# Re-timed kernel start, gate sigmoids interleaved with the up-projections, and a reordered final feed-forward and layer-norm tail

A Trainium2 kernel in Tile, reviewed for correctness before it was run.

## The reference

~~~python
import math
import jax, jax.numpy as jnp
from jax import lax
import numpy as np
D_MODEL = 1024
BATCH = 1
SEQ = 256
DEPTH = 2
CHUNK = 64
Q_BLOCK = 128
HEAD_DIM = 64
HEADS_FOX = 6
HEADS_SB = 5
HEADS_DSA = 5
IDX_HEADS = 8
IDX_DIM = 64
DSA_TOPK_MAX = 256
D_FF = 4 * D_MODEL
PLE_DIM = 256
ROPE_THETA = 10000.0
LN_EPS = 1e-5
N_BRANCH = 3
NEG = -1e30
DEEPNORM_ALPHA = (2 * DEPTH) ** 0.25
DEEPNORM_BETA = (8 * DEPTH) ** -0.25
W_FOX = HEADS_FOX * HEAD_DIM
W_SB = HEADS_SB * HEAD_DIM
W_DSA = HEADS_DSA * HEAD_DIM
IN_SPLITS = (W_FOX, W_FOX, W_FOX, HEADS_FOX,
             W_SB, W_SB, W_SB,
             W_DSA, HEAD_DIM, HEAD_DIM,
             IDX_HEADS * IDX_DIM, IDX_DIM, IDX_HEADS,
             N_BRANCH * D_MODEL)
C_IN = sum(IN_SPLITS)
kernel_name = 'hybrid_fox_stickbreak_dsa_deepnorm_block'
def split_cols(h):
    out = []
    o = 0
    for w in IN_SPLITS:
        out.append(h[..., o:o + w])
        o += w
    return out
def layer_norm(x, g, b):
    xf = x.astype(jnp.float32)
    mu = jnp.mean(xf, axis=-1, keepdims=True)
    var = jnp.mean(jnp.square(xf - mu), axis=-1, keepdims=True)
    y = (xf - mu) * lax.rsqrt(var + LN_EPS) * g.astype(jnp.float32) + b.astype(jnp.float32)
    return y.astype(x.dtype)
def rope(x, pos):
    half = x.shape[-1] // 2
    inv = ROPE_THETA ** (-jnp.arange(half, dtype=jnp.float32) / half)
    ang = pos.astype(jnp.float32)[:, None] * inv[None, :]
    cos = jnp.cos(ang)[None, :, None, :].astype(x.dtype)
    sin = jnp.sin(ang)[None, :, None, :].astype(x.dtype)
    x1, x2 = x[..., :half], x[..., half:]
    return jnp.concatenate([x1 * cos - x2 * sin, x2 * cos + x1 * sin], axis=-1)
def to_blocks(a):
    b, s = a.shape[:2]
    return jnp.moveaxis(a.reshape(b, s // Q_BLOCK, Q_BLOCK, *a.shape[2:]), 1, 0)
def from_blocks(a):
    nb, b, qb = a.shape[:3]
    return jnp.moveaxis(a, 0, 1).reshape(b, nb * qb, *a.shape[3:])
def fox_attention(q, k, v, log_f):
    b, s, h, dh = q.shape
    c = jnp.cumsum(log_f, axis=1)
    c_k = jnp.transpose(c, (0, 2, 1))[:, :, None, :]
    kpos = jnp.arange(s)
    scale = dh ** -0.5
    def block(args):
        qb, cb, bi = args
        qpos = bi * Q_BLOCK + jnp.arange(Q_BLOCK)
        logits = jnp.einsum('bqhd,bkhd->bhqk', qb, k).astype(jnp.float32) * scale
        logits = logits + jnp.transpose(cb, (0, 2, 1))[..., None] - c_k
        causal = kpos[None, :] <= qpos[:, None]
        logits = jnp.where(causal, logits, NEG)
        w = jax.nn.softmax(logits, axis=-1)
        return jnp.einsum('bhqk,bkhd->bqhd', w.astype(v.dtype), v)
    out = lax.map(block, (to_blocks(q), to_blocks(c), jnp.arange(s // Q_BLOCK)))
    return from_blocks(out).reshape(b, s, h * dh)
def stick_breaking_attention(q, k, v):
    b, s, h, dh = q.shape
    kpos = jnp.arange(s)
    scale = dh ** -0.5
    def block(args):
        qb, bi = args
        qpos = bi * Q_BLOCK + jnp.arange(Q_BLOCK)
        z = jnp.einsum('bqhd,bkhd->bhqk', qb, k).astype(jnp.float32) * scale
        strict = kpos[None, :] < qpos[:, None]
        log_not = jnp.where(strict, jax.nn.log_sigmoid(-z), 0.0)
        after = lax.cumsum(log_not, axis=3, reverse=True) - log_not
        a = jnp.where(strict, jnp.exp(jax.nn.log_sigmoid(z) + after), 0.0)
        return jnp.einsum('bhqk,bkhd->bqhd', a.astype(v.dtype), v)
    out = lax.map(block, (to_blocks(q), jnp.arange(s // Q_BLOCK)))
    return from_blocks(out).reshape(b, s, h * dh)
def dsa_attention(q, k, v, iq, ik, iw):
    b, s, h, dh = q.shape
    n_sel = min(DSA_TOPK_MAX, s // 4)
    kchunk = jnp.arange(s) // CHUNK
    bidx = jnp.arange(b)[:, None, None]
    scale = dh ** -0.5
    def block(args):
        qb, iqb, iwb, bi = args
        qchunk = (bi * Q_BLOCK + jnp.arange(Q_BLOCK)) // CHUNK
        admiss = kchunk[None, :] <= qchunk[:, None]
        idx_logits = jnp.einsum('bqhd,bkd->bqhk', iqb, ik).astype(jnp.float32)
        score = jnp.einsum('bqh,bqhk->bqk', iwb.astype(jnp.float32), jax.nn.relu(idx_logits))
        score = jnp.where(admiss[None], score, NEG)
        _, sel = lax.top_k(score, n_sel)
        sel_ok = (sel // CHUNK) <= qchunk[None, :, None]
        ks = k[bidx, sel]
        vs = v[bidx, sel]
        logits = jnp.einsum('bqhd,bqnd->bhqn', qb, ks).astype(jnp.float32) * scale
        logits = jnp.where(sel_ok[:, None], logits, NEG)
        w = jax.nn.softmax(logits, axis=-1)
        return jnp.einsum('bhqn,bqnd->bqhd', w.astype(vs.dtype), vs)
    out = lax.map(block, (to_blocks(q), to_blocks(iq), to_blocks(iw), jnp.arange(s // Q_BLOCK)))
    return from_blocks(out).reshape(b, s, h * dh)
def setup_inputs(seed: int = 0) -> dict:
    key = jax.random.key(seed)
    ks = jax.random.split(key, 20)
    n = jax.random.normal
    f32 = jnp.float32
    L = DEPTH
    bt = DEEPNORM_BETA
    return {
        'x': n(ks[0], (BATCH, SEQ, D_MODEL), f32),
        'p': n(ks[1], (DEPTH, BATCH, SEQ, PLE_DIM), f32),
        'w_in': n(ks[2], (L, D_MODEL, C_IN), f32) * D_MODEL ** -0.5,
        'b_forget': 2.0 + 0.5 * n(ks[3], (L, HEADS_FOX), f32),
        'w_up_fox': n(ks[4], (L, W_FOX, D_MODEL), f32) * W_FOX ** -0.5 * bt,
        'w_up_sb': n(ks[5], (L, W_SB, D_MODEL), f32) * W_SB ** -0.5 * bt,
        'w_up_dsa': n(ks[6], (L, W_DSA, D_MODEL), f32) * W_DSA ** -0.5 * bt,
        'w_out': n(ks[7], (L, D_MODEL, D_MODEL), f32) * D_MODEL ** -0.5 * bt,
        'ln1_g': 1.0 + 0.05 * n(ks[8], (L, D_MODEL), f32),
        'ln1_b': 0.02 * n(ks[9], (L, D_MODEL), f32),
        'w_ff_in': n(ks[10], (L, D_MODEL, D_FF), f32) * D_MODEL ** -0.5,
        'w_ff_out': n(ks[11], (L, D_FF, D_MODEL), f32) * D_FF ** -0.5 * bt,
        'w_ple': n(ks[12], (L, PLE_DIM, D_MODEL), f32) * PLE_DIM ** -0.5 * bt,
        'w_ple_gate': n(ks[13], (L, D_MODEL, D_MODEL), f32) * D_MODEL ** -0.5,
        'ln2_g': 1.0 + 0.05 * n(ks[14], (L, D_MODEL), f32),
        'ln2_b': 0.02 * n(ks[15], (L, D_MODEL), f32),
    }
def reference(x, p, w_in, b_forget, w_up_fox, w_up_sb, w_up_dsa, w_out, ln1_g, ln1_b,
              w_ff_in, w_ff_out, w_ple, w_ple_gate, ln2_g, ln2_b):
    b, s, _ = x.shape
    pos = jnp.arange(s)
    for i in range(DEPTH):
        h = x @ w_in[i]
        (fq, fk, fv, ff_logit, sq, sk, sv, dq, dk, dv, iq, ik, iw, g) = split_cols(h)
        fq = fq.reshape(b, s, HEADS_FOX, HEAD_DIM)
        fk = fk.reshape(b, s, HEADS_FOX, HEAD_DIM)
        fv = fv.reshape(b, s, HEADS_FOX, HEAD_DIM)
        log_f = jax.nn.log_sigmoid(ff_logit.astype(jnp.float32) + b_forget[i].astype(jnp.float32))
        o_fox = fox_attention(fq, fk, fv, log_f)
        o_sb = stick_breaking_attention(sq.reshape(b, s, HEADS_SB, HEAD_DIM),
                                        sk.reshape(b, s, HEADS_SB, HEAD_DIM),
                                        sv.reshape(b, s, HEADS_SB, HEAD_DIM))
        dq = rope(dq.reshape(b, s, HEADS_DSA, HEAD_DIM), pos)
        dk = rope(dk[:, :, None, :], pos)[:, :, 0, :]
        iq = rope(iq.reshape(b, s, IDX_HEADS, IDX_DIM), pos)
        ik = rope(ik[:, :, None, :], pos)[:, :, 0, :]
        o_dsa = dsa_attention(dq, dk, dv, iq, ik, iw)
        gates = jax.nn.sigmoid(g.reshape(b, s, N_BRANCH, D_MODEL))
        merged = (gates[:, :, 0] * (o_fox @ w_up_fox[i])
                  + gates[:, :, 1] * (o_sb @ w_up_sb[i])
                  + gates[:, :, 2] * (o_dsa @ w_up_dsa[i]))
        x = layer_norm(DEEPNORM_ALPHA * x + merged @ w_out[i], ln1_g[i], ln1_b[i])
        ffn = jnp.square(jax.nn.relu(x @ w_ff_in[i])) @ w_ff_out[i]
        ple = jax.nn.sigmoid(x @ w_ple_gate[i]) * (p[i] @ w_ple[i])
        x = layer_norm(DEEPNORM_ALPHA * x + ffn + ple, ln2_g[i], ln2_b[i])
    return x
_drawn_inputs = setup_inputs
def setup_inputs(seed=0):
    import zlib
    import numpy as np
    out = dict(_drawn_inputs(seed))
    spreads = {}
    factors = {'b_forget': 98.576}
    for name, (base, spread) in spreads.items():
        noise = np.random.default_rng([zlib.crc32(name.encode()), seed]).standard_normal(out[name].shape)
        drawn = base * np.exp(spread * noise) if base else spread * noise
        out[name] = __import__('jax').numpy.asarray(drawn.astype(out[name].dtype))
    for name, factor in factors.items():
        out[name] = (out[name] * factor).astype(out[name].dtype)
    return out
~~~

## The kernel before

This version passed the check below.

Parts that the change does not touch are left out, as marked.

~~~python
from contextlib import ExitStack
import numpy as np
import concourse.bass as bass
import concourse.tile as tile
from concourse import mybir
from concourse._compat import with_exitstack
from concourse.masks import make_identity
F32 = mybir.dt.float32
F32R = mybir.dt.float32r
AF = mybir.ActivationFunctionType
ALU = mybir.AluOpType
AX = mybir.AxisListType
P = 128
DM = 1024
T = 256
L = 2
KB = DM // P
HD = 64
H_FOX, H_SB, H_DSA, H_IDX = 6, 5, 5, 8
TOPK = 64
DFF = 4096
PLE = 256
EPS = 1e-5
BIG = 1e30
TAKEN = -3e38
PRODUCTS = ['fv', 'fox', 'iq1', 'iq2', 'dsa', 'sb', 'sv', 'g1', 'g2', 'g3', 'g4', 'g5']
JOBS = [('decay', 4), ('fox0', 2), ('fox2', 2), ('fox4', 1), ('idxT', 1), ('idx0', 3), ('idx1', 0), ('dsaT', 2), ('sb0', 2), ('sb2', 2), ('dsa0', 0), ('sb4', 2), ('dsa1', 1), ('dsa3', 4)]
PACE = 550
FLIGHT = 6
WR = 5
WARM = 9
WH = 5
T1K = 22
T15 = 2
T2K = 22
T3K = 7
ALPHA = (2 * L) ** 0.25
SCALE = HD ** -0.5
O_FQ, O_FK, O_FV, O_FF = 0, 384, 768, 1152
O_SQ, O_SK, O_SV = 1158, 1478, 1798
O_DQ, O_DK, O_DV = 2118, 2438, 2502
O_IQ, O_IK, O_IW, O_G = 2566, 3078, 3142, 3150
@with_exitstack
def hybrid_trunk(ctx, tc, x, p, w_in, b_forget, w_up_fox, w_up_sb, w_up_dsa, w_out,
# ... lines 45 to 47 left out
    cst = ctx.enter_context(tc.tile_pool(name="cst", bufs=1))
    wp = ctx.enter_context(tc.tile_pool(name="wp", bufs=1))
    act = ctx.enter_context(tc.tile_pool(name="act", bufs=1))
    psp = ctx.enter_context(tc.tile_pool(name="psp", bufs=4, space=bass.MemoryType.PSUM))
# ... lines 52 to 55 left out
    def ps():
        return psp.tile([P, 512], F32, tag="ps", name=nm("ps"), bufs=4)
    def pg():
        return psp.tile([P, 512], F32, tag="pg", name=nm("pg"), bufs=4)
    def t1k(dt=F32R):
        return act.tile([P, 256], dt, tag="t1k", name=nm("t1k"), bufs=T1K)
    def t2k(dt=F32R):
        return act.tile([P, 512], dt, tag="t2k", name=nm("t2k"), bufs=T2K)
    def t15(dt=F32R):
        return act.tile([P, 384], dt, tag="t15", name=nm("t15"), bufs=T15)
    def rope_parts(nh):
        if nh == 1:
            ab = act.tile([P, 2 * HD], F32, tag="t05", name=nm("t05"), bufs=2)
            return [ab[:, i * HD:(i + 1) * HD].rearrange("p (h d) -> p h d", d=HD) for i in range(2)]
        return [t15(F32)[:, :nh * HD].rearrange("p (h d) -> p h d", d=HD) for _ in range(2)]
    def t16k(dt=F32R):
        return act.tile([P, 4096], dt, tag="t16k", name=nm("t16k"), bufs=2)
    def small(w, dt=F32):
        return act.tile([P, w], dt, tag="small", name=nm("small"), bufs=24)
    def load_p(l):
        pn = act.tile([P, 2, PLE], F32, tag="t2k", name=nm("pn"), bufs=T2K)
        nc.sync.dma_start(pn, p[l, 0].rearrange("(t p) n -> p t n", p=P))
        return pn
    def wload(srcs, nk, n):
        raw = wp.tile([P, nk, n], F32, tag="wr", name=nm("wr"), bufs=WR)
        for sl, s in srcs:
            nc.sync.dma_start(raw[sl], s)
        return raw
    ALLP = slice(0, P)
    def wrows(w, l, k0, nk, c0, n):
        return [(ALLP, w[l, k0 * P:(k0 + nk) * P, c0:c0 + n].rearrange("(k p) n -> p k n", p=P))]
    nc.scalar.preload_act_table_set("natural_log_exp_and_others")
    lfh = cst.tile([P, 2, P], F32R, name="lfh")
    lfl = cst.tile([P, 2, P], F32R, name="lfl")
    nc.vector.memset(lfh.bitcast(F32), 0.0)
    nc.vector.memset(lfl.bitcast(F32), 0.0)
    ident = cst.tile([P, P], F32, name="ident")
    make_identity(nc, ident)
    p0 = load_p(0)
    def first_load(w, k, c0):
        raw = act.tile([P, 1, 512], F32, tag="t2k", name=nm("w0"), bufs=T2K)
        nc.sync.dma_start(raw, w[0, k * P:(k + 1) * P, c0:c0 + 512].rearrange("(k p) n -> p k n", p=P))
        return raw
    xs = [cst.tile([P, DM], F32, name=f"x{t}") for t in range(2)]
    def load_x(t):
        for j in range(2):
            nc.sync.dma_start(xs[t][:, j * 512:(j + 1) * 512], x[0, t * P:(t + 1) * P, j * 512:(j + 1) * 512])
    ple_raw = [first_load(w_ple, k, 0) for k in range(2)]
    load_x(0)
    gate_raw = [first_load(w_in, k, O_G) for k in range(2)]
    load_x(1)
    warm = pg()
    for _ in range(WARM):
        nc.tensor.matmul(warm[:, 0:T], lfh[:, 0, :], lfh.rearrange("p t c -> p (t c)"), start=True, stop=True)
    pinned = [0]
    def split(src, hi, lo, scale=None):
        if scale is None:
            a = nc.scalar.copy(hi, src)
            b = nc.vector.tensor_sub(lo, src, hi.bitcast(F32))
            if pinned[0]:
                tc.keep_in_program_order(a)
                tc.keep_in_program_order(b)
        else:
            nc.scalar.activation(hi, src, AF.Copy if isinstance(scale, float) else AF.Identity,
                                 scale=scale)
            nc.vector.scalar_tensor_tensor(lo, src, scale, hi.bitcast(F32),
                                           op0=ALU.mult, op1=ALU.subtract)
    def mm3(o, a, b, start, stop, skip=False):
        prods = ((a[0], b[0]), (a[0], b[1]), (a[1], b[0]))
        for i, (l, r) in enumerate(prods):
            nc.tensor.matmul(o, l, r, start=start and i == 0, stop=stop and i == 2,
                             skip_group_check=skip)
    def mm3s(outs, start, stop):
        for i in range(3):
            for o, a, b in outs:
                nc.tensor.matmul(o, a[i == 2], b[i == 1], start=start and i == 0, stop=stop and i == 2)
    def wunit(srcs, nk, n):
        raw = wload(srcs, nk, n)
        hi = wp.tile([P, nk, n], F32R, tag="wh", name=nm("wh"), bufs=WH)
        lo = wp.tile([P, nk, n], F32R, tag="wl", name=nm("wl"), bufs=WH)
        split(raw, hi, lo)
        return hi, lo
    def transpose_to(dst, src_list):
        for i, s in enumerate(src_list):
            tr = nc.tensor.transpose(dst[:, i * P:(i + 1) * P], s, ident)
            if pinned[0]:
                tc.keep_in_program_order(tr)
    def to_T(src, t, hT, lT):
        for g in range(2):
            q = ps()
            transpose_to(q, [src[:, (4 * g + i) * P:(4 * g + i + 1) * P] for i in range(4)])
            qv = q.rearrange("p (k t) -> p k t", t=P)
            split(qv, hT[:, 4 * g:4 * g + 4, t * P:(t + 1) * P], lT[:, 4 * g:4 * g + 4, t * P:(t + 1) * P])
    def new_T():
        return both_T()[0]
    def both_T():
        a = t16k()
        v = a.rearrange("p (k i t) -> p k i t", i=2, t=T)
        return (v[:, :, 0, :], v[:, :, 1, :]), a.rearrange("p (k n) -> p k n", n=2 * T)
    def tok(aT, kb, t):
        return tuple(a[:, kb, t * P:(t + 1) * P] for a in aT)
    def early_unit(srcs, nk, n):
        raw = wload(srcs, nk, n)
        hi, lo = [t2k() for _ in range(nk)], [t2k() for _ in range(nk)]
        for kk in range(nk):
            split(raw[:, kk, :], hi[kk], lo[kk])
        return hi, lo
    def blocks_of(wt, nk):
        return tuple([v[:, kk, :] for kk in range(nk)] for v in wt)
    def xstat(aT, w, l, c0, n, done, nkb=KB, nk=2, by_tile=False, mid=None, early=()):
        o = [pg(), pg()]
        units = []
        def tile_high(t, u, wt):
            for kk in range(nk):
                for i in range(2):
                    nc.tensor.matmul(o[t][:, :n], tok(aT, u * nk + kk, t)[0], wt[i][kk],
                                     start=u + kk + i == 0, stop=False)
        def tile_low(t, mid=None):
            for kb in range(nkb):
                if mid and kb == nkb // 2:
                    mid()
                nc.tensor.matmul(o[t][:, :n], tok(aT, kb, t)[1], units[kb // nk][0][kb % nk],
                                 start=False, stop=kb == nkb - 1)
            done(t, o[t])
        for u in range(nkb // nk):
            wt = early[u] if u < len(early) else blocks_of(
                wunit(wrows(w, l, u * nk, nk, c0, n), nk, n), nk)
            units.append(wt)
            if by_tile:
                tile_high(0, u, wt)
                if u == nkb // nk - 1:
                    tile_low(0, mid)
                    for v, wt in enumerate(units):
                        tile_high(1, v, wt)
                    tile_low(1)
            else:
                for t in range(2):
                    for kk in range(nk):
                        kb = u * nk + kk
                        mm3(o[t][:, :n], tok(aT, kb, t), tuple(v[kk] for v in wt),
                            kb == 0, kb == nkb - 1)
                if u == nkb // nk - 1:
                    done(0, o[0])
                    done(1, o[1])
            yield
    def run(g):
        for _ in g:
            pass
    def stats(t, j, st):
        nc.vector.bn_stats(st[:, 6 * j:6 * j + 6], xs[t][:, j * 512:(j + 1) * 512])
    def layer_norm(t, st, gt, bt, done, out_pieces=()):
        mv = small(4)
        nc.vector.bn_aggr(mv[:, 0:2], st[:, 0:12].rearrange("p (a b) -> p a b", b=6))
        nc.vector.tensor_scalar(mv[:, 2:3], mv[:, 1:2], EPS, None, op0=ALU.add)
        nc.gpsimd.tensor_tensor(mv[:, 3:4], mv[:, 2:3], eps_t[:, 0:1], op=ALU.pow)
        for c0, n in out_pieces or ((0, 512), (512, 512)):
            xp = xs[t][:, c0:c0 + n]
            j, c1 = c0 // 512, c0 % 512
            nc.vector.scalar_tensor_tensor(xp, xp, mv[:, 0:1], gt[j][:, c1:c1 + n], op0=ALU.subtract,
                                           op1=ALU.mult)
            nc.vector.scalar_tensor_tensor(xp, xp, mv[:, 3:4], bt[j][:, c1:c1 + n], op0=ALU.mult,
                                           op1=ALU.add)
            if out_pieces:
                nc.sync.dma_start(out[0, t * P:(t + 1) * P, c0:c0 + n], xp)
            elif done:
                done(t, j)
    def ln_params(g, b, l):
        ts = []
        for a in (g, b):
            halves = []
            for j in range(2):
                q = t2k(F32)
                nc.gpsimd.dma_start(q, bass.AP(tensor=a.tensor, offset=a.offset + l * DM + j * 512,
                                               ap=[[0, P], [1, 512]]))
                halves.append(q)
            ts.append(halves)
        return ts
    def half_T(hT, lT):
        def f(t, j):
            q = ps()
            transpose_to(q, [xs[t][:, (4 * j + i) * P:(4 * j + i + 1) * P] for i in range(4)])
            qv = q.rearrange("p (k t) -> p k t", t=P)
            split(qv, hT[:, 4 * j:4 * j + 4, t * P:(t + 1) * P], lT[:, 4 * j:4 * j + 4, t * P:(t + 1) * P])
        return f
    def ple_done(j):
        def f(t, o):
            pe[j, t] = t2k(F32)
            nc.scalar.copy(pe[j, t], o)
        return f
    def p_T(pn):
        q = ps()
        for t in range(2):
            for b in range(2):
                nc.tensor.transpose(q[:, b * T + t * P:b * T + (t + 1) * P], pn[:, t, b * P:(b + 1) * P], ident)
        pT = tuple(t2k().rearrange("p (k t) -> p k t", t=T) for _ in range(2))
        split(q.rearrange("p (k t) -> p k t", t=T), *pT)
        return pT
    def ple_products(l, pT, early=()):
        for j in range(2):
            run(xstat(pT, w_ple, l, j * 512, 512, ple_done(j), nkb=2, early=early if j == 0 else ()))
            yield
    pe = {}
    pinned[0] = 1
    def pin(ins):
        if pinned[0]:
            tc.keep_in_program_order(ins)
    def first_unit(raw):
        hi = wp.tile([P, 1, 512], F32R, tag="wh", name=nm("wh"), bufs=WH)
        lo = wp.tile([P, 1, 512], F32R, tag="wl", name=nm("wl"), bufs=WH)
        split(raw, hi, lo)
        return hi, lo
    KINDS = ((0, 0), (1, 0), (0, 1))
    def products(outs, blocks, start, stop, kinds=KINDS):
        for i, (a, b) in enumerate(kinds):
            for n, (aT, kb, w) in enumerate(blocks):
                for t, o in outs:
                    pin(nc.tensor.matmul(o, tok(aT, kb, t)[a], w[b][:, 0, :], start=start and i + n == 0,
                                         stop=stop and i == len(kinds) - 1 and n == len(blocks) - 1))
    q = ps()
    for t in range(2):
        for b in range(2):
            pin(nc.tensor.transpose(q[:, b * T + t * P:b * T + (t + 1) * P], p0[:, t, b * P:(b + 1) * P], ident))
    qv = q.rearrange("p (k t) -> p k t", t=T)
    pT0 = tuple(t2k().rearrange("p (k t) -> p k t", t=T) for _ in range(2))
    pin(nc.vector.tensor_copy(pT0[0], qv))
    pin(nc.vector.tensor_sub(pT0[1], qv, pT0[0].bitcast(F32)))
    ple_o = [(t, pg()) for t in range(2)]
    products(ple_o, [(pT0, 0, first_unit(ple_raw[0]))], True, False)
    w1 = first_unit(ple_raw[1])
    xT = new_T()
    to_xT = half_T(*xT)
    for j in range(2):
        to_xT(0, j)
    products(ple_o, [(pT0, 1, w1)], False, True)
    gate_o = [(t, pg()) for t in range(2)]
    gate_w = [first_unit(raw) for raw in gate_raw]
    blocks = [(xT, k, gate_w[k]) for k in range(2)]
    products(gate_o[:1], blocks, True, False, KINDS[:2])
    for j in range(2):
        to_xT(1, j)
    products(gate_o[:1], blocks, False, False, KINDS[2:])
    products(gate_o[1:], blocks, True, False)
    def second_half():
        run(xstat(pT0, w_ple, 0, 512, 512, ple_done(1), nkb=2))
        yield
    ple = second_half()
    eps_t = cst.tile([P, 2], F32, name="eps_t")
    nc.vector.memset(eps_t[:, 0:1], -0.5)
    nc.vector.memset(eps_t[:, 1:2], 1.0)
    nc.vector.memset(eps_t[0:64, 1:2], SCALE)
    stage = act.tile([P, 768], F32, tag="t16k", name="stage", bufs=2)
    def tri(ap, n, keep, fill, op, base, cm, step):
        nc.gpsimd.memset(ap, keep)
        nc.gpsimd.affine_select(out=ap, in_=ap, compare_op=op, fill=fill, base=base,
                                pattern=[[step, n]], channel_multiplier=cm)
    tri(stage[:, 0:128], 128, -1.0, 0.0, ALU.is_gt, 0, 1, -1)
    trin = cst.tile([P, P], F32R, name="trin")
    nc.vector.tensor_copy(trin, stage[:, 0:128])
    tri(stage[:, 128:256], 128, 1.0, 0.0, ALU.is_ge, 0, -1, 1)
    nc.gpsimd.memset(stage[:, 256:384], 1.0)
    upr = cst.tile([P, 256], F32R, name="upr")
    nc.vector.tensor_copy(upr, stage[:, 128:384])
    negones = cst.tile([P, P], F32R, name="negones")
    nc.vector.tensor_scalar(negones, stage[:, 256:384], -1.0, None, op0=ALU.mult)
    mfox = cst.tile([P, 384], F32, name="mfox")
    nc.gpsimd.memset(mfox[:, 128:256], 0.0)
    tri(mfox[:, 0:128], 128, 0.0, BIG, ALU.is_ge, 0, 1, -1)
    tri(mfox[:, 256:384], 128, 0.0, BIG, ALU.is_ge, 0, 1, -1)
    smask = cst.tile([P, 3], F32, name="smask")
    spick = cst.tile([P, 3], F32, name="spick")
    for tl, r0 in ((smask, 8), (spick, 0)):
        nc.gpsimd.memset(tl, 0.0)
        for r in (0, 1):
            for b in (0, 32):
                nc.gpsimd.affine_select(out=tl, in_=tl, compare_op=ALU.not_equal, fill=1.0,
                                        base=-(65 * r + r0 + b), pattern=[[-2, 3]], channel_multiplier=1)
    cmask = cst.tile([P, 2], F32, name="cmask")
# ... lines 333 to 337 left out
    sel = cst.tile([P, 3, T], F32R, name="sel")
    cT = cst.tile([P, T], F32R, name="cT")
    rope = cst.tile([P, 4, HD], F32, name="rope")
    bf = cst.tile([P, L, H_FOX], F32, name="bf")
    for l in range(L):
        vhl = t16k()[:, 0:3584].rearrange("p (i t c) -> p i t c", i=2, t=2)
        vh, vl = vhl[:, 0], vhl[:, 1]
        def do_rope(t, src, nh, dst, dup=1):
            s3 = src.rearrange("p (h d) -> p h d", d=HD)
            a, b = rope_parts(nh)
            nc.vector.tensor_mul(a, s3, rope[:, t, None, :].to_broadcast([P, nh, HD]))
            hf = HD // 2
            nc.vector.tensor_mul(b[:, :, 0:hf], s3[:, :, hf:HD],
                                 rope[:, 2 + t, None, 0:hf].to_broadcast([P, nh, hf]))
            nc.vector.tensor_mul(b[:, :, hf:HD], s3[:, :, 0:hf],
                                 rope[:, 2 + t, None, hf:HD].to_broadcast([P, nh, hf]))
            if dup == 1:
                nc.gpsimd.tensor_add(dst.rearrange("p (h d) -> p h d", d=HD), a, b)
            else:
                nc.gpsimd.tensor_add(dst.rearrange("p (h d) -> p h d", d=HD),
                                     a.to_broadcast([P, dup, HD]), b.to_broadcast([P, dup, HD]))
        gates = {}
        def gate(c, early=()):
            def done(t, o):
                g = t2k(F32)
                nc.scalar.copy(g, o)
                gates[c, t] = g
            return xstat(xT, w_in, l, O_G + c * 512, 512, done, by_tile=c == 0,
                         mid=second_T if c == 0 else None, early=early)
        def second_T():
            for j in range(2):
                to_xT(1, j)
        if l:
            run(gate(0, gate_early))
        else:
            for u in range(1, KB // 2):
                wt = wunit(wrows(w_in, 0, 2 * u, 2, O_G, 512), 2, 512)
                if u == 1:
                    for t, o in ple_o:
                        pe[0, t] = t2k(F32)
                        pin(nc.scalar.copy(pe[0, t], o))
                for t, o in gate_o:
                    for kk in range(2):
                        mm3(o, tok(xT, 2 * u + kk, t), tuple(v[:, kk, :] for v in wt), False,
                            2 * u + kk == KB - 1)
            pinned[0] = 0
            for t, o in gate_o:
                gates[0, t] = t2k(F32)
                nc.scalar.copy(gates[0, t], o)
            nc.sync.dma_start(rope, rope_tab)
            nc.sync.dma_start(bf, bass.AP(tensor=b_forget.tensor, offset=b_forget.offset,
                                          ap=[[0, P], [H_FOX, L], [1, H_FOX]]))
        def wstat(n, unit, done):
            o = [pg() for _ in range((n + 1) // 2)]
            for kb in range(KB):
                wt = unit(kb)
                for i in range(n):
                    oi = o[i // 2][:, (i % 2) * T:(i % 2 + 1) * T]
                    hi, lo = (w[:, 0, i * P:(i + 1) * P] for w in wt)
                    rh, rl = xT[0][:, kb, :], xT[1][:, kb, :]
                    nc.tensor.matmul(oi, hi, rh, start=kb == 0 and i % 2 == 0, stop=False,
                                     skip_group_check=True)
                    nc.tensor.matmul(oi, hi, rl, start=False, stop=False, skip_group_check=True)
                    nc.tensor.matmul(oi, lo, rh, start=False, stop=kb == KB - 1, skip_group_check=True)
                if kb == KB - 1:
                    done(o)
                yield
        fT = []
        def fox_done(o):
            for i in range(3):
                pr = (t2k(), t2k())
                for s in range(2):
                    sl = slice(s * T, (s + 1) * T)
                    split(o[i][:, sl], pr[0][:, sl], pr[1][:, sl],
                          scale=-SCALE if 2 * i + s < 3 else None)
                fT.append(pr)
        y = small(12).rearrange("p (t h) -> p t h", t=2)
        def fv_done(t, o):
            split(o[:, 0:384], vh[:, t, 0:384], vl[:, t, 0:384])
            nc.vector.tensor_add(y[:, t, :], o[:, 384:390], bf[:, l, :])
        def decay():
# ... lines 419 to 422 left out
        def decay_logs():
            ya = small(12).rearrange("p (t h) -> p t h", t=2)
            nc.scalar.activation(ya, y, AF.Abs)
            nc.scalar.activation(ya, ya, AF.Exp, scale=-1.0)
            nc.scalar.activation(ya, ya, AF.Ln, bias=1.0)
            lf = small(12).rearrange("p (t h) -> p t h", t=2)
            nc.vector.scalar_tensor_tensor(lf, y, 0.0, ya, op0=ALU.min, op1=ALU.subtract)
            lfv = [a.rearrange("p t (g c) -> p t g c", c=32) for a in (lfh, lfl)]
            pos, neg = slice(0, H_FOX), slice(8, 8 + H_FOX)
            lf4 = lf[:, :, None, :].to_broadcast([P, 2, 4, H_FOX])
            nc.vector.tensor_copy(lfv[0][:, :, :, pos], lf4)
            nc.vector.tensor_scalar(lfv[0][:, :, :, neg], lf4, -1.0, None, op0=ALU.mult)
            nc.vector.tensor_sub(lfv[1][:, :, :, pos], lf4, lfv[0][:, :, :, pos].bitcast(F32))
            nc.vector.tensor_scalar(lfv[1][:, :, :, neg], lfv[1][:, :, :, pos].bitcast(F32), -1.0, None,
# ... lines 437 to 474 left out
        M = {}
        def idx_scores(t):
            nk = (t + 1) * P
            sc = act.tile([P, 256], F32, tag="sc", name=nm("sc"), bufs=2)
# ... lines 479 to 509 left out
            mt = act.tile([P, 256], F32, tag="mt", name=nm("mt"), bufs=2)
# ... lines 511 to 561 left out
        def t3k(dt=F32R):
            return act.tile([P, 2, 384], dt, tag="t3k", name=nm("t3k"), bufs=T3K)
# ... lines 564 to 597 left out
        def fox_heads(h0):
# ... lines 599 to 605 left out
            return softmax_heads(h0, [(part(0, h), part(1, h), sums(h)) for h in (h0, h0 + 1)],
                                 lambda t: mfox[:, 0:P] if t == 0 else mfox[:, P:3 * P])
        def dsa_heads(hs):
            def part(h):
                r0 = (h % 2) * 64
# ... lines 611 to 617 left out
        def sb_unit(kb):
            raw = wp.tile([P, 1, 640], F32, tag="wr", name=nm("wr"), bufs=WR)
# ... lines 620 to 622 left out
            hi = wp.tile([P, 1, 640], F32R, tag="wh", name=nm("wh"), bufs=WH)
            lo = wp.tile([P, 1, 640], F32R, tag="wl", name=nm("wl"), bufs=WH)
# ... lines 625 to 633 left out
        def strict(a, m):
            for i in range(m):
                v = a[:, i, :].rearrange("p (c t) -> p c t", t=P)[:, 0:3:2, :]
                nc.gpsimd.affine_select(out=v, in_=v, compare_op=ALU.is_gt, fill=0.0, base=0,
                                        pattern=[[0, 2], [1, P]], channel_multiplier=-1)
        def sb_heads(hs):
            m = len(hs)
            u, sp, sph, spl = t3k(F32), t3k(F32), t3k(), t3k()
# ... lines 642 to 726 left out
        def up_unit(j, kbs):
# ... lines 728 to 739 left out
            raw = wp.tile([P, 2, 512], F32, tag="wr", name=nm("wr"), bufs=WR)
            for sl, kk, s in srcs:
                nc.sync.dma_start(raw[sl, kk, :], s)
            wt = (wp.tile([P, 2, 512], F32R, tag="wh", name=nm("wh"), bufs=WH),
                  wp.tile([P, 2, 512], F32R, tag="wl", name=nm("wl"), bufs=WH))
# ... lines 745 to 763 left out
        products = {
            "fox": (KB, 768, lambda: wstat(6, lambda kb: wunit(wrows(w_in, l, kb, 1, O_FQ, 768), 1, 768),
                                           fox_done)),
            "fv": (KB, 390, lambda: xstat(xT, w_in, l, O_FV, 390, fv_done)),
            "iq2": (KB, 264, lambda: xstat(xT, w_in, l, O_IQ + 320, 264, c2_done)),
            "iq1": (KB, 320, lambda: xstat(xT, w_in, l, O_IQ, 320, c1_done)),
            "dsa": (KB, 384, lambda: xstat(xT, w_in, l, O_DQ + 64, 384, c4_done)),
            "sv": (KB, 384, lambda: xstat(xT, w_in, l, O_SV, 384, c3_done)),
            "sb": (KB, 640, lambda: wstat(5, sb_unit, sb_done))}
        for c in range(1, 6):
            products[f"g{c}"] = (KB, 512, lambda c=c: gate(c))
        jobs = {"decay": (("fv",), lambda: decay()), "idxT": (("iq1", "iq2"), idx_T),
                "idx0": (("iq1", "iq2"), lambda: idx_scores(0)),
                "idx1": (("iq1", "iq2"), lambda: idx_scores(1)),
                "dsaT": (("dsa", "sv"), dsa_T)}
        for h in (0, 2, 4):
            jobs[f"fox{h}"] = (("fox", "fv"), lambda h=h: fox_heads(h))
        for hs in ((0, 1), (2, 3), (4,)):
            jobs[f"sb{hs[0]}"] = (("sb", "sv"), lambda hs=hs: sb_heads(hs))
        for hs in ((0,), (1, 2), (3, 4)):
            jobs[f"dsa{hs[0]}"] = (("dsa", "sv", "iq1", "iq2"), lambda hs=hs: dsa_heads(hs))
        emitted, finished, flight, wait, ups, n_up = set(), set(), [], 0, up(), 0
        before_up = {name for name in jobs if name[:3] == "fox" or name[:2] == "sb"}
        def gemm():
            for name in PRODUCTS:
                _, n, f = products[name]
                for _ in f():
                    yield n
                emitted.add(name)
        units, todo, more = gemm(), list(JOBS), True
        while more or todo or flight:
            for g in list(flight):
                if next(g[1], True):
                    flight.remove(g)
                    finished.add(g[0])
            wait -= 1
            while todo and emitted >= set(jobs[todo[0][0]][0]) and wait <= 0 and len(flight) < FLIGHT:
                name, wait = todo.pop(0)
                flight.append((name, jobs[name][1]()))
                next(flight[-1][1])
            if not more and n_up < 2 and finished >= before_up and (todo or flight):
                next(ups)
                n_up += 1
            cols = 0
            while more and cols < PACE:
                n = next(units, 0)
                more = n > 0
                cols += n if n not in (768, 640) else n // 2
        zero = small(1)
        nc.vector.tensor_scalar(zero, last[0], -2.0, None, op0=ALU.is_lt)
        for c in range(6):
            for t in range(2):
                nc.scalar.activation(gates[c, t], gates[c, t], AF.Sigmoid, bias=zero)
        up_ready.append(True)
        gated()
        run(ups)
        lg1, lb1 = ln_params(ln1_g, ln1_b, l)
        x1T, x1_both = both_T()
        to_x1T = half_T(*x1T)
        st1 = [small(12) for _ in range(2)]
        def out_done(j):
            def f(t, o):
                xh = xs[t][:, j * 512:(j + 1) * 512]
                nc.vector.scalar_tensor_tensor(xh, xh, ALPHA, o, op0=ALU.mult, op1=ALU.add)
                stats(t, j, st1[t])
                if j == 1:
                    layer_norm(t, st1[t], lg1, lb1, to_x1T if t == 0 else None)
                    if t == 1:
                        next(ple)
            return f
        step = xstat(mT, w_out, l, 0, 512, out_done(0))
        next(step)
        next(step)
        merged(1)
        run(step)
        step = xstat(mT, w_out, l, 512, 512, out_done(1), by_tile=True)
        for _ in range(3):
            next(step)
        pgate_early = [early_unit(wrows(w_ple_gate, l, 0, 2, 0, 512), 2, 512)]
        run(step)
        def pgate_done(j):
            def f(t, o):
                g = t2k(F32)
                nc.scalar.activation(g, o, AF.Sigmoid)
                nc.gpsimd.tensor_mul(g, g, pe[j, t])
                xh = xs[t][:, j * 512:(j + 1) * 512]
                nc.vector.scalar_tensor_tensor(xh, xh, ALPHA, g, op0=ALU.mult, op1=ALU.add)
            return f
        def second_x1T():
            for j in range(2):
                to_x1T(1, j)
        run(xstat(x1T, w_ple_gate, l, 0, 512, pgate_done(0), by_tile=True, mid=second_x1T,
                  early=pgate_early))
        acc = [[pg() for _ in range(2)] for _ in range(2)]
        def ff_in(c):
            pz = [ps() for _ in range(4)]
            for u in range(4):
                wt = wunit(wrows(w_ff_in, l, 2 * u, 2, c * 512, 512), 2, 512)
                for kk in range(2):
                    for i in range(4):
                        nc.tensor.matmul(pz[i], wt[0][:, kk, i * P:(i + 1) * P], x1_both[:, 2 * u + kk, :],
                                         start=u + kk == 0, stop=False, skip_group_check=True)
                for kk in range(2):
                    for i in range(4):
                        nc.tensor.matmul(pz[i][:, 0:T], wt[1][:, kk, i * P:(i + 1) * P],
                                         x1T[0][:, 2 * u + kk, :], start=False,
                                         stop=2 * u + kk == KB - 1, skip_group_check=True)
            hs = []
            for i in range(2):
                r = t2k(F32)
                for k in range(2):
                    z, rk = pz[2 * i + k], r[:, k * T:(k + 1) * T]
                    nc.scalar.copy(rk, z[:, T:2 * T])
                    nc.vector.tensor_add(rk, z[:, 0:T], rk)
                h = t2k(F32)
                nc.vector.scalar_tensor_tensor(h, r, 0.0, r, op0=ALU.max, op1=ALU.mult)
                pr = (t2k(), t2k())
                split(h, *pr)
                hs.append(tuple(a.rearrange("p (k t) -> p k t", t=T) for a in pr))
            return hs
        NC = DFF // 512
        def ff_out(c, hs):
            units = [wunit(wrows(w_ff_out, l, 4 * c + i, 1, 0, DM), 1, DM) for i in range(4)]
            if c < NC - 1:
                seq = [(t, j, i) for i in range(4) for t in range(2) for j in range(2)]
            else:
                seq = [(t, j, i) for t in range(2) for j in range(2) for i in range(4)]
            for t, j, i in seq:
                mm3(acc[t][j], [a[:, i % 2, t * P:(t + 1) * P] for a in hs[i // 2]],
                    [w[:, 0, j * 512:(j + 1) * 512] for w in units[i]],
                    c == 0 and i == 0, c == NC - 1 and i == 3)
        prev = None
        for c in range(NC):
            hs = ff_in(c)
            if c == 2 and l < L - 1:
                tc.keep_in_program_order(nc.scalar.preload_act_table_set("natural_log_exp_and_others"))
            if c == NC - 1 and l < L - 1:
                p1 = load_p(l + 1)
                ple_early = [early_unit(wrows(w_ple, l + 1, 0, 2, 0, 512), 2, 512)]
                gate_early = [early_unit(wrows(w_in, l + 1, 0, 2, O_G, 512), 2, 512)]
            if prev is not None:
                ff_out(c - 1, prev)
            else:
                run(xstat(x1T, w_ple_gate, l, 512, 512, pgate_done(1)))
            prev = hs
        lg2, lb2 = ln_params(ln2_g, ln2_b, l)
        if l < L - 1:
            pT1 = p_T(p1)
        ff_out(NC - 1, prev)
        if l < L - 1:
            xT = new_T()
            to_xT = half_T(*xT)
        for t in range(2):
            pieces = [(0, 512), (512, 512)] if l < L - 1 or t == 0 else [(0, 512), (512, 256), (768, 256)]
            st = small(12)
            for j in range(2):
                xh = xs[t][:, j * 512:(j + 1) * 512]
                nc.vector.tensor_add(xh, xh, acc[t][j])
                stats(t, j, st)
            if l < L - 1:
                layer_norm(t, st, lg2, lb2, None)
                if t == 0:
                    ple = ple_products(l + 1, pT1, ple_early)
                    next(ple)
                    for j in range(2):
                        to_xT(0, j)
            else:
                layer_norm(t, st, lg2, lb2, None, pieces)
_INS = ['x', 'p', 'w_in', 'b_forget', 'w_up_fox', 'w_up_sb', 'w_up_dsa', 'w_out', 'ln1_g', 'ln1_b',
        'w_ff_in', 'w_ff_out', 'w_ple', 'w_ple_gate', 'ln2_g', 'ln2_b']
_OUTS = [((1, T, DM), 'float32')]
def _rope_table():
    half = HD // 2
    ex = -np.arange(half, dtype=np.float32) / np.float32(half)
    inv = (10000.0 ** ex.astype(np.float64)).astype(np.float32)
    ang = (np.arange(T, dtype=np.float32)[:, None] * inv[None, :]).astype(np.float64)
    c, s = np.cos(ang).astype(np.float32), np.sin(ang).astype(np.float32)
    tab = np.stack([np.concatenate([c, c], 1), np.concatenate([-s, s], 1)])
    return np.ascontiguousarray(tab.reshape(2, 2, P, HD).transpose(2, 0, 1, 3).reshape(P, 4, HD))
def kernel(**inputs):
    import concourse.bacc as _bacc
    from concourse.bass_utils import run_bass_kernel_spmd as _run
    nc = _bacc.Bacc("TRN2", target_bir_lowering=False, num_devices=1)
    arrays, args = {}, []
    ins = [(n, np.ascontiguousarray(inputs[n])) for n in _INS] + [('rope', _rope_table())]
    for name, a in ins:
        arrays[f"in_{name}_dram"] = a
        args.append(nc.dram_tensor(f"in_{name}_dram", a.shape, mybir.dt.from_np(a.dtype), kind="ExternalInput").ap())
    for i, (shape, dtype) in enumerate(_OUTS):
        dt = mybir.dt.from_np(np.dtype(dtype))
        args.append(nc.dram_tensor(f"out_{i}_dram", shape, dt, kind="ExternalOutput").ap())
# ... lines 955 to 959 left out
~~~

## The change

The change shortens the phases in which the tensor engine idles. At the start, loads and hi/lo splits are cut into smaller pieces and pinned in a hand-chosen order, so that PLE and gate products begin as soon as their first operands land; extra warm-up matmuls fill the remaining gap. In the middle, the gate sigmoids are spread between up-projection steps instead of all running first. In the last layer, part of the token-tile-1 feed-forward work is held back to overlap the layer norm of tile 0, and the output is scaled and stored in pieces.

~~~diff
--- before.py
+++ after.py
@@ -27,9 +27,9 @@
 JOBS = [('decay', 4), ('fox0', 2), ('fox2', 2), ('fox4', 1), ('idxT', 1), ('idx0', 3), ('idx1', 0), ('dsaT', 2), ('sb0', 2), ('sb2', 2), ('dsa0', 0), ('sb4', 2), ('dsa1', 1), ('dsa3', 4)]
 PACE = 550
 FLIGHT = 6
 WR = 5
-WARM = 9
+WARM = (10, 3)
 WH = 5
 T1K = 22
 T15 = 2
 T2K = 22
@@ -90,24 +90,31 @@
     nc.vector.memset(lfh.bitcast(F32), 0.0)
     nc.vector.memset(lfl.bitcast(F32), 0.0)
     ident = cst.tile([P, P], F32, name="ident")
     make_identity(nc, ident)
-    p0 = load_p(0)
+    p0 = act.tile([P, 2, PLE], F32, tag="t2k", name="p0", bufs=T2K)
+    for t in range(2):
+        nc.sync.dma_start(p0[:, t, :], p[0, 0, t * P:(t + 1) * P, :])
     def first_load(w, k, c0):
         raw = act.tile([P, 1, 512], F32, tag="t2k", name=nm("w0"), bufs=T2K)
         nc.sync.dma_start(raw, w[0, k * P:(k + 1) * P, c0:c0 + 512].rearrange("(k p) n -> p k n", p=P))
         return raw
     xs = [cst.tile([P, DM], F32, name=f"x{t}") for t in range(2)]
-    def load_x(t):
-        for j in range(2):
-            nc.sync.dma_start(xs[t][:, j * 512:(j + 1) * 512], x[0, t * P:(t + 1) * P, j * 512:(j + 1) * 512])
+    def load_x(t, j):
+        nc.sync.dma_start(xs[t][:, j * 512:(j + 1) * 512], x[0, t * P:(t + 1) * P, j * 512:(j + 1) * 512])
     ple_raw = [first_load(w_ple, k, 0) for k in range(2)]
-    load_x(0)
-    gate_raw = [first_load(w_in, k, O_G) for k in range(2)]
-    load_x(1)
+    load_x(0, 0)
+    gate_raw = [first_load(w_in, 0, O_G)]
+    load_x(1, 0)
+    gate_raw += [first_load(w_in, k, O_G) for k in range(1, 4)]
+    load_x(0, 1)
+    load_x(1, 1)
     warm = pg()
-    for _ in range(WARM):
-        nc.tensor.matmul(warm[:, 0:T], lfh[:, 0, :], lfh.rearrange("p t c -> p (t c)"), start=True, stop=True)
+    def warm_up(n):
+        for _ in range(n):
+            tc.keep_in_program_order(nc.tensor.matmul(
+                warm[:, 0:T], lfh[:, 0, :], lfh.rearrange("p t c -> p (t c)"), start=True, stop=True))
+    warm_up(WARM[0])
     pinned = [0]
     def split(src, hi, lo, scale=None):
         if scale is None:
             a = nc.scalar.copy(hi, src)
@@ -207,19 +214,25 @@
         mv = small(4)
         nc.vector.bn_aggr(mv[:, 0:2], st[:, 0:12].rearrange("p (a b) -> p a b", b=6))
         nc.vector.tensor_scalar(mv[:, 2:3], mv[:, 1:2], EPS, None, op0=ALU.add)
         nc.gpsimd.tensor_tensor(mv[:, 3:4], mv[:, 2:3], eps_t[:, 0:1], op=ALU.pow)
-        for c0, n in out_pieces or ((0, 512), (512, 512)):
-            xp = xs[t][:, c0:c0 + n]
-            j, c1 = c0 // 512, c0 % 512
+        def centred(c0, n):
+            xp, j, c1 = xs[t][:, c0:c0 + n], c0 // 512, c0 % 512
             nc.vector.scalar_tensor_tensor(xp, xp, mv[:, 0:1], gt[j][:, c1:c1 + n], op0=ALU.subtract,
                                            op1=ALU.mult)
+        def scaled(c0, n):
+            xp, j, c1 = xs[t][:, c0:c0 + n], c0 // 512, c0 % 512
             nc.vector.scalar_tensor_tensor(xp, xp, mv[:, 3:4], bt[j][:, c1:c1 + n], op0=ALU.mult,
                                            op1=ALU.add)
-            if out_pieces:
-                nc.sync.dma_start(out[0, t * P:(t + 1) * P, c0:c0 + n], xp)
-            elif done:
-                done(t, j)
+        for j in range(2):
+            centred(j * 512, 512)
+            if not out_pieces:
+                scaled(j * 512, 512)
+                if done:
+                    done(t, j)
+        for c0, n in out_pieces:
+            scaled(c0, n)
+            nc.sync.dma_start(out[0, t * P:(t + 1) * P, c0:c0 + n], xs[t][:, c0:c0 + n])
     def ln_params(g, b, l):
         ts = []
         for a in (g, b):
             halves = []
@@ -258,44 +271,77 @@
     pinned[0] = 1
     def pin(ins):
         if pinned[0]:
             tc.keep_in_program_order(ins)
-    def first_unit(raw):
+    first = {}
+    def first_hi(raw):
         hi = wp.tile([P, 1, 512], F32R, tag="wh", name=nm("wh"), bufs=WH)
         lo = wp.tile([P, 1, 512], F32R, tag="wl", name=nm("wl"), bufs=WH)
-        split(raw, hi, lo)
-        return hi, lo
-    KINDS = ((0, 0), (1, 0), (0, 1))
-    def products(outs, blocks, start, stop, kinds=KINDS):
+        pin(nc.scalar.copy(hi, raw))
+        return hi, lo, raw
+    def first_lo(w):
+        pin(nc.vector.tensor_sub(w[1], w[2], w[0].bitcast(F32)))
+    HH, LH, HL = (0, 0), (1, 0), (0, 1)
+    def products(o, ts, aT, kb, w, *kinds, stop=False):
         for i, (a, b) in enumerate(kinds):
-            for n, (aT, kb, w) in enumerate(blocks):
-                for t, o in outs:
-                    pin(nc.tensor.matmul(o, tok(aT, kb, t)[a], w[b][:, 0, :], start=start and i + n == 0,
-                                         stop=stop and i == len(kinds) - 1 and n == len(blocks) - 1))
+            for t in ts:
+                pin(nc.tensor.matmul(o[t], tok(aT, kb, t)[a], w[b][:, 0, :], start=t not in first.setdefault(id(o), []),
+                                     stop=stop and i == len(kinds) - 1))
+                first[id(o)].append(t)
     q = ps()
     for t in range(2):
         for b in range(2):
             pin(nc.tensor.transpose(q[:, b * T + t * P:b * T + (t + 1) * P], p0[:, t, b * P:(b + 1) * P], ident))
     qv = q.rearrange("p (k t) -> p k t", t=T)
     pT0 = tuple(t2k().rearrange("p (k t) -> p k t", t=T) for _ in range(2))
-    pin(nc.vector.tensor_copy(pT0[0], qv))
-    pin(nc.vector.tensor_sub(pT0[1], qv, pT0[0].bitcast(F32)))
-    ple_o = [(t, pg()) for t in range(2)]
-    products(ple_o, [(pT0, 0, first_unit(ple_raw[0]))], True, False)
-    w1 = first_unit(ple_raw[1])
+    def p_parts(k):
+        pin(nc.vector.tensor_copy(pT0[0][:, k, :], qv[:, k, :]))
+        pin(nc.vector.tensor_sub(pT0[1][:, k, :], qv[:, k, :], pT0[0][:, k, :].bitcast(F32)))
+    p_parts(0)
+    warm_up(WARM[1])
+    w0 = first_hi(ple_raw[0])
+    p_parts(1)
+    first_lo(w0)
+    ple_o, gate_o = [pg(), pg()], [pg(), pg()]
+    products(ple_o, (0, 1), pT0, 0, w0, HH, LH, HL)
+    w1 = first_hi(ple_raw[1])
+    first_lo(w1)
     xT = new_T()
     to_xT = half_T(*xT)
-    for j in range(2):
-        to_xT(0, j)
-    products(ple_o, [(pT0, 1, w1)], False, True)
-    gate_o = [(t, pg()) for t in range(2)]
-    gate_w = [first_unit(raw) for raw in gate_raw]
-    blocks = [(xT, k, gate_w[k]) for k in range(2)]
-    products(gate_o[:1], blocks, True, False, KINDS[:2])
-    for j in range(2):
-        to_xT(1, j)
-    products(gate_o[:1], blocks, False, False, KINDS[2:])
-    products(gate_o[1:], blocks, True, False)
+    def x_transposed(t, j):
+        q = ps()
+        transpose_to(q, [xs[t][:, (4 * j + i) * P:(4 * j + i + 1) * P] for i in range(4)])
+        return q.rearrange("p (k t) -> p k t", t=P), [a[:, 4 * j:4 * j + 4, t * P:(t + 1) * P] for a in xT]
+    q, (h, lo) = x_transposed(0, 0)
+    g0 = first_hi(gate_raw[0])
+    pin(nc.vector.tensor_copy(h, q))
+    pin(nc.vector.tensor_sub(lo, q, h.bitcast(F32)))
+    products(ple_o, (0, 1), pT0, 1, w1, HH, LH, HL, stop=True)
+    q, (h, lo) = x_transposed(1, 0)
+    pin(nc.scalar.copy(h, q))
+    products(gate_o, (0,), xT, 0, g0, HH, LH)
+    first_lo(g0)
+    products(gate_o, (1,), xT, 0, g0, HH)
+    g1 = first_hi(gate_raw[1])
+    pin(nc.vector.tensor_sub(lo, q, h.bitcast(F32)))
+    products(gate_o, (0,), xT, 0, g0, HL)
+    products(gate_o, (0,), xT, 1, g1, HH, LH)
+    products(gate_o, (1,), xT, 0, g0, LH)
+    products(gate_o, (1,), xT, 1, g1, HH)
+    products(gate_o, (1,), xT, 0, g0, HL)
+    products(gate_o, (1,), xT, 1, g1, LH)
+    first_lo(g1)
+    products(gate_o, (0, 1), xT, 1, g1, HL)
+    g2 = first_hi(gate_raw[2])
+    first_lo(g2)
+    g3 = first_hi(gate_raw[3])
+    first_lo(g3)
+    products(gate_o, (0, 1), xT, 2, g2, HH, LH, HL)
+    g45 = wunit(wrows(w_in, 0, 4, 2, O_G, 512), 2, 512)
+    to_xT(0, 1)
+    products(gate_o, (0, 1), xT, 3, g3, HH, LH)
+    to_xT(1, 1)
+    products(gate_o, (0, 1), xT, 3, g3, HL)
     def second_half():
         run(xstat(pT0, w_ple, 0, 512, 512, ple_done(1), nkb=2))
         yield
     ple = second_half()
@@ -309,15 +355,12 @@
         nc.gpsimd.affine_select(out=ap, in_=ap, compare_op=op, fill=fill, base=base,
                                 pattern=[[step, n]], channel_multiplier=cm)
     tri(stage[:, 0:128], 128, -1.0, 0.0, ALU.is_gt, 0, 1, -1)
     trin = cst.tile([P, P], F32R, name="trin")
-    nc.vector.tensor_copy(trin, stage[:, 0:128])
     tri(stage[:, 128:256], 128, 1.0, 0.0, ALU.is_ge, 0, -1, 1)
     nc.gpsimd.memset(stage[:, 256:384], 1.0)
     upr = cst.tile([P, 256], F32R, name="upr")
-    nc.vector.tensor_copy(upr, stage[:, 128:384])
     negones = cst.tile([P, P], F32R, name="negones")
-    nc.vector.tensor_scalar(negones, stage[:, 256:384], -1.0, None, op0=ALU.mult)
     mfox = cst.tile([P, 384], F32, name="mfox")
     nc.gpsimd.memset(mfox[:, 128:256], 0.0)
     tri(mfox[:, 0:128], 128, 0.0, BIG, ALU.is_ge, 0, 1, -1)
     tri(mfox[:, 256:384], 128, 0.0, BIG, ALU.is_ge, 0, 1, -1)
@@ -369,22 +412,25 @@
                 to_xT(1, j)
         if l:
             run(gate(0, gate_early))
         else:
-            for u in range(1, KB // 2):
-                wt = wunit(wrows(w_in, 0, 2 * u, 2, O_G, 512), 2, 512)
-                if u == 1:
-                    for t, o in ple_o:
+            for u in range(2, KB // 2):
+                wt = g45 if u == 2 else wunit(wrows(w_in, 0, 2 * u, 2, O_G, 512), 2, 512)
+                if u == 2:
+                    for t, o in enumerate(ple_o):
                         pe[0, t] = t2k(F32)
                         pin(nc.scalar.copy(pe[0, t], o))
-                for t, o in gate_o:
+                for t, o in enumerate(gate_o):
                     for kk in range(2):
                         mm3(o, tok(xT, 2 * u + kk, t), tuple(v[:, kk, :] for v in wt), False,
                             2 * u + kk == KB - 1)
+            for t, o in enumerate(gate_o):
+                gates[0, t] = t2k(F32)
+                pin(nc.scalar.copy(gates[0, t], o))
+            pin(nc.vector.tensor_copy(trin, stage[:, 0:128]))
+            pin(nc.vector.tensor_copy(upr, stage[:, 128:384]))
+            pin(nc.vector.tensor_scalar(negones, stage[:, 256:384], -1.0, None, op0=ALU.mult))
             pinned[0] = 0
-            for t, o in gate_o:
-                gates[0, t] = t2k(F32)
-                nc.scalar.copy(gates[0, t], o)
             nc.sync.dma_start(rope, rope_tab)
             nc.sync.dma_start(bf, bass.AP(tensor=b_forget.tensor, offset=b_forget.offset,
                                           ap=[[0, P], [H_FOX, L], [1, H_FOX]]))
         def wstat(n, unit, done):
@@ -810,13 +856,20 @@
                 more = n > 0
                 cols += n if n not in (768, 640) else n // 2
         zero = small(1)
         nc.vector.tensor_scalar(zero, last[0], -2.0, None, op0=ALU.is_lt)
-        for c in range(6):
-            for t in range(2):
-                nc.scalar.activation(gates[c, t], gates[c, t], AF.Sigmoid, bias=zero)
+        def sigmoids(*cs, behind=True):
+            for c in cs:
+                for t in range(2):
+                    a = nc.scalar.activation(gates[c, t], gates[c, t], AF.Sigmoid, bias=zero)
+                    if behind:
+                        tc.keep_in_program_order(a)
+        sigmoids(0, 2, behind=False)
         up_ready.append(True)
         gated()
+        for cs in ((4,), (), (5,), (1,), (), (3,), ()):
+            next(ups)
+            sigmoids(*cs)
         run(ups)
         lg1, lb1 = ln_params(ln1_g, ln1_b, l)
         x1T, x1_both = both_T()
         to_x1T = half_T(*x1T)
@@ -881,18 +934,23 @@
                 split(h, *pr)
                 hs.append(tuple(a.rearrange("p (k t) -> p k t", t=T) for a in pr))
             return hs
         NC = DFF // 512
+        held = []
         def ff_out(c, hs):
             units = [wunit(wrows(w_ff_out, l, 4 * c + i, 1, 0, DM), 1, DM) for i in range(4)]
+            work = [(c, i, hs, units[i]) for i in range(4)]
             if c < NC - 1:
-                seq = [(t, j, i) for i in range(4) for t in range(2) for j in range(2)]
+                seq = [(t, j, w) for w in work for t in range(2) for j in range(2)]
+                if c == NC - 2 and l == L - 1:
+                    held.append(work[-1])
+                    seq = seq[:-2]
             else:
-                seq = [(t, j, i) for t in range(2) for j in range(2) for i in range(4)]
-            for t, j, i in seq:
-                mm3(acc[t][j], [a[:, i % 2, t * P:(t + 1) * P] for a in hs[i // 2]],
-                    [w[:, 0, j * 512:(j + 1) * 512] for w in units[i]],
-                    c == 0 and i == 0, c == NC - 1 and i == 3)
+                seq = [(t, j, w) for t in range(2) for j in range(2) for w in (held + work if t else work)]
+            for t, j, (cw, i, h, unit) in seq:
+                mm3(acc[t][j], [a[:, i % 2, t * P:(t + 1) * P] for a in h[i // 2]],
+                    [w[:, 0, j * 512:(j + 1) * 512] for w in unit],
+                    cw == 0 and i == 0, cw == NC - 1 and i == 3)
         prev = None
         for c in range(NC):
             hs = ff_in(c)
             if c == 2 and l < L - 1:
@@ -913,21 +971,21 @@
         if l < L - 1:
             xT = new_T()
             to_xT = half_T(*xT)
         for t in range(2):
-            pieces = [(0, 512), (512, 512)] if l < L - 1 or t == 0 else [(0, 512), (512, 256), (768, 256)]
+            pieces = [(0, 512), (512, 256), (768, 256)]
             st = small(12)
             for j in range(2):
                 xh = xs[t][:, j * 512:(j + 1) * 512]
                 nc.vector.tensor_add(xh, xh, acc[t][j])
                 stats(t, j, st)
             if l < L - 1:
                 layer_norm(t, st, lg2, lb2, None)
                 if t == 0:
+                    for j in range(2):
+                        to_xT(0, j)
                     ple = ple_products(l + 1, pT1, ple_early)
                     next(ple)
-                    for j in range(2):
-                        to_xT(0, j)
             else:
                 layer_norm(t, st, lg2, lb2, None, pieces)
 _INS = ['x', 'p', 'w_in', 'b_forget', 'w_up_fox', 'w_up_sb', 'w_up_dsa', 'w_out', 'ln1_g', 'ln1_b',
         'w_ff_in', 'w_ff_out', 'w_ple', 'w_ple_gate', 'ln2_g', 'ln2_b']
~~~

## The check

The check is the build for the chip, then a run in the instruction-level simulator with its race detector on. The run must end, and the outputs must be finite and agree with the reference within bounds. The ways it can end:

A. it passes
B. a data race: two accesses to the same memory (SBUF, PSUM or DRAM) that nothing orders, a PSUM bank conflict among them
C. a semaphore race: a wait that different increments can meet, or an increment or clear that is not ordered with a wait and can change what the wait sees
D. deadlock or hang: instructions wait on each other for ever, whether the build finds the cycle, the simulator stops, or the run times out
E. NaN or inf turns up in an output or on the way
F. wrong values: finite, but they differ from the reference by more than the check allows
G. a read of memory that was never written or still holds another tile's data, or an access out of bounds
H. the build refuses the kernel: no space, an operand or instruction that the hardware rules do not allow, or a check of the builder such as low-precision accumulation
I. the chip stops the program with an error

## The review, before the run

**Up-projection and sigmoids (least trust).** Previously all twelve sigmoids preceded `gated()` and `run(ups)`. Now only columns 0 and 2 do, and the rest follow `next(ups)` in the order 4, 5, 1, 3. All six columns are covered exactly once.

A gating multiply emitted before its sigmoid would use the raw gate, because Tile orders conflicting accesses by program order. Seven `next(ups)` calls must also not exhaust the generator. The body of `up()` is not shown.

One layout fits: five steps per column half, with fox done at step 2, sb at step 4 and dsa at step 5. Two steps run earlier through `n_up < 2`. Then 4 is ready before its third remaining step, 1 before the fifth, 3 before the seventh and 5 before the eighth, which `run(ups)` takes. The just-in-time placing looks derived from real steps, but this is inferred. Pinning the sigmoids follows program order and adds no cycle.

**Opening accumulation.** The terms per token tile were counted.
- `gate_o[0]` gets HH, LH and HL for k=0, 1, 2 and 3.
- `gate_o[1]` gets k=0 HH/LH/HL, k=1 HH/LH, the shared k=1 HL, then k=2 and k=3 in full.
- `g45` supplies blocks 4 and 5, and u=3 supplies 6 and 7.
- `start=t not in first.setdefault(id(o), [])` is true once per bank. Both lists stay alive, so their ids cannot collide.
- The PLE group stops on HL for both tiles. The gate group stops at kb 7 through `mm3`.
- Each `pg` tile is a whole bank, so no group clears another's written-bits.

**Operand readiness.** `lo` of x(1,0) is written before the first tile-1 LH product. `first_lo(g0)` and `first_lo(g1)` precede their HL uses. `qv` keeps naming the p transpose after `q` is rebound. Blocks 0–3 need only the first halves of x.

**Slots at the start.**
- `pg`: warm + 2 + 2 = 5 tiles over 4 slots. The last warm matmul precedes `ple_o`, so `gate_o[1]` can take its slot.
- `ps`: the fifth tile reuses the p transpose, whose last reader is `p_parts(1)`.
- `wh`/`wl`: `g3` is the sixth unit and reuses `w0`; `g45` reuses `w1`. Both have finished on the pinned tensor queue.
- `t2k`: about 13 of 22 slots even with no release.

**Stage.** The reads for `trin`, `upr` and `negones` move past the `vhl = t16k()` call. The slot is taken at the first write, in `fv_done`, so `stage` is still valid. The copies depend only on GpSimd and earlier vector work. In the visible code nothing overwrites `stage` and nothing reads the three constants before the copies. They run once at l=0 and persist.

**Held feed-forward work.** At c=6 of the last layer, `seq[:-2]` drops exactly (t=1, j=0) and (t=1, j=1) of unit 3. At c=7, `held + work if t` restores one for each j. Start and stop use `cw`, so stop still falls on c=7, i=3. Weight slots are one held plus four new, exactly `WH = 5`; the fourth new unit needs only older units, which are finished. The held activations add two `t2k` tiles to four current ones and four layer-norm ones. At l=0 `held` stays empty.

**Layer norm.** `centred` runs on both halves, then `scaled` on (0,512), (512,256) and (768,256). For 768, j=1 and c1=256 index `bt` correctly. Each store follows its own scale, and later scales touch disjoint columns. The non-output path keeps its old order.

**End of layer 0.** Transposes of x before the PLE products use `ps`, while the products take the banks of `acc[0]`, which the adds have released.

**Other.** The split `p0` load covers both halves. Each Vector subtraction has at most one PSUM operand. The copy into F32R on Vector was already used for `pT0`. No visible reference to the removed `KINDS` or `first_unit` remains.

A 79%, B 2%, C 1%, D 5%, E 1%, F 7%, G 2%, H 3%, I 0%.

Forecast: A

## The result

The version passed the check. It also gave the right result on a Trainium2 chip.

## Why

No earlier try and no run with a part left out is shown. The pass shows that the places below hold together; the slips named are reasoned from the code and were not run.

**Opening banks.** The tag `pg` has four slots. The code first writes `warm`, `ple_o[0]`, `ple_o[1]`, `gate_o[0]` and `gate_o[1]`, which is five tiles. `ple_o` is read out only at `if u == 2:`, far later, so `gate_o[1]` needs the slot of `warm`.

That slot is free because `warm_up(WARM[1])` stands before `products(ple_o, (0, 1), pT0, 0, w0, HH, LH, HL)`. Had the second warm-up stood after the first tile-1 gate product, that product would have come earlier in code and waited for a slot held by a later warm-up matmul. Both are pinned, so the build could not have swapped them.

**Accumulation.** `start=t not in first.setdefault(id(o), [])` starts each bank once. Blocks 0 to 3 come from `g0` to `g3`, and `for u in range(2, KB // 2):` adds blocks 4 to 7. Every block thus gets its three products once per tile.

Leaving the range at 1 would have added blocks 2 and 3 twice. On the chip, a second start in one bank would have dropped the earlier sum without an error, as the Trainium skill's "PSUM — Partial Sum Buffer" states for a second first-matmul flag. The `id(o)` key is sound because both lists stay alive.

**Split operands.** In the gate products, tile 1 of `x` uses only its high part until the second `pin(nc.vector.tensor_sub(lo, q, h.bitcast(F32)))`, and its first LH product follows that line. `first_lo(g0)` and `first_lo(g1)` precede the HL products that read them.

**The staging tile.** The copies from `stage` now come after `vhl = t16k()[:, 0:3584]` in code. Tag `t16k` has two slots, taken by `xT` and `stage`, so `vhl` must wait for one of them. A slot is given at the first write, and the visible first write of `vhl` is in `fv_done`, after the pinned copies. A write to `vhl` ahead of the copies would have needed a slot whose last readers came later.

**Held feed-forward work.** The order in `seq` puts unit 3 last, with t=1, j=0 and j=1 at the very end. `seq = seq[:-2]` therefore removes exactly two entries, and `held + work if t` returns one per j. The test `cw == 0 and i == 0, cw == NC - 1 and i == 3` uses the unit's own chunk, so a held product neither starts nor stops a group.

The held unit and the four new ones need five slots, and `WH = 5`. Using `units` of the current chunk for the held entry would have multiplied activations by the wrong weights.

**Layer norm and stores.** On the output path both halves are centred before any is scaled; the other path keeps its order. Each store follows the `scaled` call on the same columns, and the pieces (0,512), (512,256), (768,256) cover 1024 columns without overlap.

**Sigmoids.** Columns 0 and 2 come first, then 4, 5, 1 and 3. Each column is done once. Correct values show that no gate was multiplied before its sigmoid, and the finished build shows that seven `next(ups)` calls did not exhaust the generator.

**Not settled.** The body of `up()` is left out, so which step reads which gate is not shown. How much slack the slot counts leave in the left-out parts is not shown either.

## On a chip

The chip run shown gave the right result, but a right result once does not prove every ordering. By the Trainium skill's "PSUM — Partial Sum Buffer", the chip does not guard the written-bits, so a wrong start flag shows only as wrong numbers; the code here gives each `ple_o` and `gate_o` sum one start, and repeated runs are not shown.

## The review in hindsight

The forecast was right. The steps that decided it were the counts: "warm + 2 + 2 = 5 tiles over 4 slots" with the last warm-up ahead of `ple_o`, the list of HH, LH and HL per block, and "`seq[:-2]` drops exactly (t=1, j=0) and (t=1, j=1) of unit 3". Each closed a deadlock or wrong-value path with a line of code.

The `stage` step was also sound. It noticed that the reads moved past `vhl = t16k()` and answered with the first-write rule and `fv_done`.

The sigmoid step rested on a guessed layout of `up()`, and the review said so with "this is inferred". Under that layout the order 4, 5, 1, 3 fits whether or not two steps ran early, so it was a fair basis for leaving only small chances to D and F. The pass is consistent with the guess but does not confirm the layout itself.

## What to carry to other kernels

When pinned work is moved to fill idle time, list the tiles of each tag in order of first write and find, for every tile beyond the slot count, the last use of the tile it replaces; where that write and that use are both pinned on one engine, that use must come earlier in code. When products of one sum are split up or held back, tally each term once per output and check that the start still falls on the product issued first into its bank and the stop on the one issued last; a flag taken from the loop that now issues a held term, or from the index of a term that has moved, can break this. When a step is moved behind a generator, count the generator's steps against the reads it feeds.
